# A change to a kernel

A Trainium2 kernel in raw Bass. Each change is traced through the code before it is run; then its result is given, and at the end why.

## The inputs

From the reference program:

~~~python
D_MODEL = 1024
BATCH = 1
SEQ = 256
DEPTH = 2
N_EVEN = (DEPTH + 1) // 2
N_ODD = DEPTH // 2
HEAD_DIM = 64
CONV_W = 3
A_W = D_MODEL // 2
B_W = D_MODEL - A_W
POOL_WINDOWS = (2, 4, 8, 16)
N_POOL = len(POOL_WINDOWS)
POOL_G = B_W // N_POOL
EV_IN_W = 3 * A_W + B_W
MIX_W = A_W + B_W
H_FOX = D_MODEL // (2 * HEAD_DIM)
H_MOBA = D_MODEL // (2 * HEAD_DIM)
H_ATT = H_FOX + H_MOBA
ATT_W = H_ATT * HEAD_DIM
OD_IN_W = 3 * ATT_W + H_FOX
ATTN_SCALE = HEAD_DIM ** -0.5
FOX_Q_BLOCK = 128
MOBA_BLOCK = 256
MOBA_TOPK = 3
MOBA_Q_CHUNK = 32
T5_BUCKETS = 32
T5_MAX_DIST = 128
FORGET_BIAS_INIT = 2.0
D_FF = 2816
RMS_EPS = 1e-6
GRID_W = 64
CTX_LEN = 256
N_MIXERS = 2
N_A = (DEPTH + 1) // 2
N_B = DEPTH // 2
MLA_HEADS = 8
QK_NOPE = 128
QK_ROPE = 64
V_DIM = 128
QK_DIM = QK_NOPE + QK_ROPE
Q_LORA = 384
KV_LORA = 256
ROPE_THETA = 10000.0
Q_BLOCK = 128
GM_CHUNK = 128
GM_GROUPS = 8
GM_HALF = 2 * D_MODEL
GM_GROUP_DIM = GM_HALF // GM_GROUPS
FFN_HIDDEN = 4 * D_MODEL
N_MOD = 6
def setup_inputs(seed=0):
    out = dict(first_inputs(seed))
    for name, value in second_inputs(seed + 1).items():
        if name != "x":
            out[name + "_2"] = value
    return out
def setup_inputs(seed=0):
    import zlib
    import numpy as np
    out = dict(_drawn_inputs(seed))
    spreads = {}
    factors = {'ffn_conv_b': 7.127,
     'ctx_2': 3.587,
     'norm_mix_g_2': 3.264,
     'mla_q_a_norm_2': 8.0,
     'mla_kv_a_norm_2': 8.0,
     'mla_q_norm_2': 8.0,
     'mla_k_norm_2': 8.0,
     'gm_ln_g_2': 5.544,
     'gm_ln_b_2': 24.295,
     'gm_bs_2': 5.722,
     'norm_ffn_g_2': 4.521}
    for name, (base, spread) in spreads.items():
        noise = np.random.default_rng([zlib.crc32(name.encode()), seed]).standard_normal(out[name].shape)
        drawn = base * np.exp(spread * noise) if base else spread * noise
        out[name] = jnp.asarray(drawn.astype(out[name].dtype))
    for name, factor in factors.items():
        out[name] = (out[name] * factor).astype(out[name].dtype)
    return out
~~~

## The kernel

This version passes the check below. Parts that the changes do not touch are left out, as marked.

~~~python
from contextlib import ExitStack
import concourse.bass as bass
from concourse import mybir
F32 = mybir.dt.float32
F32R = mybir.dt.float32r
ALU = mybir.AluOpType
ACT = mybir.ActivationFunctionType
AX = mybir.AxisListType
P = 128
S = 256
TT = S // P
D = 1024
# ... lines 13 to 16 left out
GMH = 2048
EPS = 1e-6
SLOTS = 4
# ... lines 20 to 30 left out
C_ID, C_U, C_MASK, C_TAB, C_COS, C_SIN = 0, 128, 384, 512, 576, 704
# ... lines 32 to 44 left out
class Aff:
    def __init__(self, c, reg=None, k=0):
        self.c, self.reg, self.k = c, reg, k
    def __add__(self, n):
        return Aff(self.c + n, self.reg, self.k)
    def __sub__(self, n):
        return self + (-n)
    def __mul__(self, n):
        return Aff(self.c * n, self.reg, self.k * n)
def val(x):
    if not isinstance(x, Aff):
        return x
    return x.c if x.reg is None else x.reg * x.k + x.c
def build(nc, I, out):
    ctx = ExitStack()
    with ctx:
# ... lines 61 to 70 left out
        side = sb("side", [P, SLOTS, 1024])
        acc = sb("acc", [P, 5, 1024])
# ... lines 73 to 75 left out
        st = sb("st", [P, 88])
# ... lines 77 to 83 left out
        rstd = sb("rstd", [P, 40])
        half = sb("half", [P, 8])
        rel = sb("rel", [33, 8])
        ps = [ctx.enter_context(nc.psum_tensor(f"ps{i}", [P, 512], F32)) for i in range(8)]
        ident = cst[:, C_ID:C_ID + P]
# ... lines 89 to 117 left out
        def add(src, kb, n, at=0):
            width.append(sum(k * m for _, k, m, _ in (src if isinstance(src, list) else [(0, kb, n, 0)])))
            straight[len(width) - 1] = src if isinstance(src, list) else [(src, kb, n, at)]
# ... lines 121 to 182 left out
        T_WO = len(width)
        for j in range(4):
            add(t_src(I["mla_wo_2"][0], 2), 2, D, j)
        T_RELU0 = add_paired(*relu_sources(0), R_STEPS)
        T_GMV = len(width)
        gm_w = I["gm_w_in_2"][0]
        gmv_v = kview(gm_w)
        for j in range(8):
            add(lambda j: gmv_v[:, 4 * (j % 2):4 * (j % 2) + 4, GMH + 512 * (j // 2):GMH + 512 * (j // 2) + 512],
                4, 512, j)
        GM_STEPS = GMH // 256
# ... lines 194 to 199 stand in the diff
        U_FFN1 = U_FFN0 + 16
        U_BC1 = U_FFN1 + 32
        U_RELU0 = U_BC1 + 3
        U_BC2 = U_RELU0 + 32
        U_GM = U_BC2 + 5
        U_BC3 = U_GM + 16
        raw_full = [sem(f"raw_full{i}") for i in range(SLOTS)]
        hi_done, lo_done, w_used = sem("hi_done"), sem("lo_done"), sem("w_used")
        side_full = [sem(f"side_full{i}") for i in range(SLOTS)]
        side_used = sem("side_used")
        in_h, in_cst, in_rows, in_small = sem("in_h"), sem("in_cst"), sem("in_rows"), sem("in_small")
# ... lines 211 to 215 left out
        xhi_done, xn_ready = sem("xhi_done"), sem("xn_ready")
        acc_zero, ada_done, ada_ps, mod_step, mod_ready = (
            sem("acc_zero"), sem("ada_done"), sem("ada_ps"), sem("mod_step"), sem("mod_ready"))
# ... lines 219 to 232 left out
        GM = group("gm", "v", "mu", "sq", "rstd", "norm", "gain", "vn", "ws_in", "ws_ps", "ws", "bs_in", "u", "vs", "m_ps",
                   "t", "prod", "ahi", "a_ready")
        block = ctx.enter_context(nc.Block())
        NORM = {n: k for k, n in enumerate(
            ["ev", "ffn0", "od", "ffn1", "ctx", "lat", "relu0", "gm", "relu1"])}
        H_READY = {"ffn0": 0, "od": 2, "ffn1": 4, "final": 6, "lat": 8, "relu0": 10, "gm": 12, "relu1": 14, "out": 16}
        RSTD = {n: k for k, n in enumerate(
            ["ev", "ffn0", "od", "ffn1", "ctx", "final", "lat", "relu0", "gm", "relu1"])}
        RCOL = dict({n: 2 * k for n, k in NORM.items()}, final=18)
        RESIDUAL = {n: k for k, n in enumerate(["ffn0", "od", "ffn1", "final", "relu0", "gm", "relu1", "out"])}
        MOD_COUNT = {"ctx": 1, "lat": 1, "relu0": 2, "gm": 3, "relu1": 4}
        @block.sync
        def _(sp):
# ... lines 246 to 254 left out
            def load_gated(layer, base):
# ... lines 256 to 259 left out
                with sp.Fori(0, LOOP1 - LOOP0) as i:
# ... lines 261 to 263 left out
                    for m, (src, k, n) in enumerate(views):
# ... lines 265 to 270 left out
            def load_paired(f, w, base, steps, loop0, loop1):
# ... lines 272 to 274 left out
                with sp.Fori(0, (loop1 - loop0) // 2) as i:
# ... lines 276 to 280 left out
                    for m, (src, k, n) in enumerate(views):
# ... lines 282 to 312 left out
            for t in range(T_GMV, T_GM):
                load(t)
            load_paired(f_src(gm_w), t_src(I["gm_w_out_2"][0], 2), T_GM, GM_STEPS, 2, 6)
# ... lines 316 to 326 left out
        def _(act):
            def split(t):
                t = t if isinstance(t, Aff) else Aff(t)
                if t.c >= N_TILES:
                    return
                s, w = t.c % SLOTS, width[t.c]
                act.wait_ge(raw_full[s], val(Aff(landed[t.c], t.reg, t.k * 16 // SLOTS)))
                if t.c >= SLOTS:
                    act.wait_ge(w_used, val(t - (SLOTS - 1)))
                nc.scalar.activation(w_hi[s][:, 0:w], raw[s][:, 0:w], ACT.Copy).then_inc(hi_done, 1)
            act.dma_start(cst[:, :], I["consts"][:, 0:C_ALL]).then_inc(in_cst, 16)
            def squares(name, src):
                for t in range(TT):
# ... lines 340 to 347 left out
                    nc.scalar.activation(junk, src[:, t, :], ACT.Square, accum_out=st[:, c:c + 1]).then_inc(sq_done, 1)
            def gains(name, gain, shift=None):
                k = NORM[name]
# ... lines 351 to 354 left out
                for i in range(4):
                    act.wait_ge(xt_ps, 4 * k + i + 1)
                    for m in range(2):
                        b = 2 * i + m
                        if shift is None:
                            last = nc.scalar.activation(xf[:, b, :], ps[i][:, m * S:m * S + S], ACT.Copy, scale=gain(b))
# ... lines 361 to 416 left out
            def gated(n, base):
                g = FFN[n]
                def step(j, par):
# ... lines 420 to 430 left out
                    nc.scalar.activation(a_hi[:, par * 512:par * 512 + 512], f_p, ACT.Copy).then_inc(g["ahi"], 1)
# ... lines 432 to 461 left out
            def at_exp(i):
                act.wait_ge(AT["max"], 2 * i + 2)
                src = at_s[:, i % 2, :] if i < FOX else ps[i % 2]
                for t, (c0, c1) in enumerate(SEG):
                    nc.scalar.activation(at_s[:, i % 2, c0:c1], src[:, c0:c1], ACT.Exp,
                                         bias=st[:, 32 + 4 * (i % 2) + t:33 + 4 * (i % 2) + t],
                                         accum_out=st[:, 34 + 4 * (i % 2) + t:35 + 4 * (i % 2) + t]).then_inc(AT["exp"], 1)
# ... lines 469 to 502 left out
            for t in range(KT):
                nc.scalar.activation(wk(KVL * t, KVL), kva[:, t, 0:KVL], ACT.Square, accum_out=st[:, 48 + t:49 + t]).then_inc(LA["lsq"], 1)
            for t in range(TT):
                nc.scalar.activation(wk(KT * KVL + QL * t, QL), cq[:, t, :], ACT.Square, accum_out=st[:, 52 + t:53 + t]).then_inc(LA["lsq"], 1)
            for t in range(KT):
                nc.scalar.activation(wk(KT * KVL + TT * QL + ROPE * t, ROPE), kva[:, t, KVL:], ACT.Square, accum_out=st[:, 64 + t:65 + t])\
# ... lines 509 to 524 left out
            def la_values(i):
# ... lines 526 to 529 left out
                for t in range(KT):
                    nc.scalar.activation(la_junk[:, NOPE * t:NOPE * t + NOPE], ps[t // 2][:, 256 * (t % 2):256 * (t % 2) + NOPE], ACT.Square,
                                         accum_out=st[:, 72 + t:73 + t]).then_inc(LA["a_sq"], 1)
                for t in range(TT):
                    nc.scalar.activation(la_junk[:, KT * NOPE + QKD * t:KT * NOPE + QKD * t + QKD], ps[2][:, QKD * t:QKD * t + QKD], ACT.Square,
                                         accum_out=st[:, 76 + t:77 + t]).then_inc(LA["a_sq"], 1)
# ... lines 536 to 545 left out
            for i in range(MH + 1):
# ... lines 547 to 551 left out
                if i < MH:
                    act.wait_ge(LA["max"], i + 1)
                    for t in range(TT):
                        nc.scalar.activation(la_p[:, t, :], ps[4 + t][:, :], ACT.Exp, scale=QKD ** -0.5,
                                             bias=st[:, 82 + t:83 + t], accum_out=st[:, 84 + t:85 + t]).then_inc(LA["exp"], 1)
# ... lines 557 to 564 left out
            def relu(n, base):
                g = RELU[n]
                def step(j, par):
                    f = j * 2 + (base - 1) if j.c else Aff(base)
                    act.wait_ge(w_used, val(f + 1))
                    nc.scalar.activation(r_r, ps[par][:, :], ACT.Relu).then_inc(g["relu"], 1)
                    split(f + 4)
                    act.wait_ge(g["sq"], val(j + 1))
                    nc.scalar.activation(a_hi[:, par * 512:par * 512 + 512], r_s[par], ACT.Copy).then_inc(g["ahi"], 1)
                    if j.c:
                        split(f + 5)
                for j in range(2):
                    step(Aff(j), j % 2)
                with act.Fori(0, 6) as i:
                    for m in range(2):
                        step(Aff(2 + m, i, 2), m)
                for j in range(14, R_STEPS):
                    step(Aff(j), j % 2)
            norm("relu0", h, lambda b: mod[:, 40 + b:41 + b], lambda b: mod[:, 32 + b:33 + b], late=T_RELU0 + 3)
            relu(0, T_RELU0)
            norm("gm", h, lambda b: mod[:, 24 + b:25 + b], lambda b: mod[:, 16 + b:17 + b], late=T_GMV + 3)
            gm_v = wk(0, 4096).rearrange("p (t d) -> p t d", t=TT)
# ... lines 587 to 596 stand in the diff
                    junk = ps[4 + c][:, :] if t else acc[:, 3 + c // 2, 512 * (c % 2):512 * (c % 2) + 512]
# ... lines 598 to 603 stand in the diff
                f = j * 2 + (T_GM - 1) if j.c else Aff(T_GM)
                act.wait_ge(w_used, val(f + 1))
                nc.scalar.activation(gm_u, ps[par][:, :], ACT.Gelu).then_inc(GM["u"], 1)
                split(f + 4)
                act.wait_ge(GM["prod"], val(j + 1))
                nc.scalar.activation(a_hi[:, par * 512:par * 512 + 512], gm_t[par], ACT.Copy).then_inc(GM["ahi"], 1)
                if j.c:
                    split(f + 5)
            act.wait_ge(GM["ws"], 2)
            for j in range(2):
                gm_step(Aff(j), j % 2)
            with act.Fori(0, 2) as i:
                for m in range(2):
                    gm_step(Aff(2 + m, i, 2), m)
            for j in range(6, GM_STEPS):
                gm_step(Aff(j), j % 2)
# ... lines 620 to 654 left out
        gm_v = wk(0, 4096).rearrange("p (t d) -> p t d", t=TT)
        gm_bs, gm_wst, gm_ws = wk(4096, 1024), wk(5120, 1024), wk(6144, 1024)
# ... lines 657 to 661 left out
        def _(dve):
            steps = [0]
            def chain(ins):
                steps[0] += 1
                ins.then_inc(dve_step, 1)
                dve.wait_ge(dve_step, steps[0])
            def split(t):
                t = t if isinstance(t, Aff) else Aff(t)
                if t.c >= N_TILES:
                    return
                s, w = t.c % SLOTS, width[t.c]
                dve.wait_ge(hi_done, val(t + 1))
                nc.vector.tensor_tensor(w_lo[s][:, 0:w], raw[s][:, 0:w], w_hi[s][:, 0:w].bitcast(F32), ALU.subtract)\
                    .then_inc(lo_done, 1)
            def scale(name, src):
                for t in range(TT):
                    dve.wait_ge(rstd_ready, 2 * RSTD[name] + t + 1)
                    c = RCOL[name] + t
                    nc.vector.tensor_scalar(hs[:, t, :], src[:, t, :], rstd[:, c:c + 1], None, ALU.mult).then_inc(hs_ready, 1)
            def take(name):
                k = NORM[name]
                for i in range(4):
# ... lines 684 to 686 left out
                    nc.vector.tensor_tensor(xn_lo3[:, 2 * i:2 * i + 2, :], xf[:, 2 * i:2 * i + 2, :],
                                            xn_hi3[:, 2 * i:2 * i + 2, :].bitcast(F32), ALU.subtract).then_inc(xn_ready, 1)
# ... lines 689 to 693 left out
            def residual(name, last, gate=None):
                for t in range(TT):
# ... lines 696 to 699 left out
                    for c in range(2):
                        hv = h[:, t, 512 * c:512 * c + 512]
                        part = ps[4 + 2 * t + c][:, :]
                        if gate is not None:
                            tmp = wk(6144 + 512 * c, 512)
                            chain(nc.vector.tensor_tensor(tmp, part, gate[:, 512 * c:512 * c + 512], ALU.mult))
# ... lines 706 to 708 left out
            def ada(s, slot, kb, also=None):
                s = s if isinstance(s, Aff) else Aff(s)
                tile = side[:, s.c % SLOTS, :]
                dve.wait_ge(side_full[s.c % SLOTS], val(Aff(16 * (s.c // SLOTS + 1), s.reg, s.k * 4)))
                if also is not None:
                    nc.vector.scalar_tensor_tensor(acc[:, also, :], tile, cs[:, bass.ds(val(kb + 8), 1)], acc[:, also, :],
                                                   ALU.mult, ALU.add)
                nc.vector.scalar_tensor_tensor(acc[:, slot, :], tile, cs[:, bass.ds(val(kb), 1)], acc[:, slot, :],
                                               ALU.mult, ALU.add).then_inc(side_used, 1)
# ... lines 718 to 720 left out
            def shift_cols(dst, sums, layer, comp):
                return nc.vector.tensor_tensor(mod[:, dst:dst + 8], sums, bias_cols(layer, comp), ALU.add)
            def gain_cols(dst, sums, layer, comp, g):
                chain(shift_cols(dst, sums, layer, comp))
                return nc.vector.scalar_tensor_tensor(mod[:, dst:dst + 8], mod[:, dst:dst + 8], 1.0, g, ALU.add, ALU.mult)
            def gate_rows(slot, banks, unit):
                dve.wait_ge(side_full[unit % SLOTS], 16 * (unit // SLOTS + 1))
                for c in range(2):
                    last = nc.vector.tensor_tensor(acc[:, slot, 512 * c:512 * c + 512], ps[banks[c]][:, :],
                                                   side[:, unit % SLOTS, 512 * c:512 * c + 512], ALU.add)
                last.then_inc(side_used, 1)
# ... lines 732 to 746 left out
            chain(nc.vector.tensor_tensor(ev_s0[:, :, 1:272], ev_u[:, :, 1:272], ev_u[:, :, 0:271], ALU.add))
            chain(nc.vector.tensor_tensor(ev_s1[:, :, 3:272], ev_s0[:, 1:4, 3:272], ev_s0[:, 1:4, 1:270], ALU.add))
            chain(nc.vector.tensor_tensor(ev_s0[:, 2:4, 7:272], ev_s1[:, 1:3, 7:272], ev_s1[:, 1:3, 3:268], ALU.add))
            chain(nc.vector.tensor_tensor(ev_s1[:, 2, 15:272], ev_s0[:, 3, 15:272], ev_s0[:, 3, 7:264], ALU.add))
            sums = [ev_s0[:, 0, :], ev_s1[:, 0, :], ev_s0[:, 2, :], ev_s1[:, 2, :]]
            for g in range(4):
                nc.vector.tensor_tensor(ev_p[:, g, 0:16], sums[g][:, 16:32], pool_tab[:, g, :], ALU.mult)
                last = nc.vector.scalar_tensor_tensor(ev_p[:, g, 16:S], sums[g][:, 32:272], 1.0 / (2 << g),
                                                      ev_u[:, g, 32:272], ALU.mult, ALU.subtract)
            chain(last)
            nc.vector.tensor_tensor(ev_p[:, :, 0:16], ev_p[:, :, 0:16], ev_u[:, :, 16:32], ALU.subtract).then_inc(EV["pool_ready"], 1)
            for m in range(2):
# ... lines 759 to 761 left out
                nc.vector.tensor_tensor(ev_cv[:, :, 2:258], ps[(3 + 3 * m) % 4][:, :].rearrange("p (b t) -> p b t", b=2),
                                        ev_c, ALU.mult).then_inc(EV["prod"], 1)
                split(t + 4)
                dve.wait_ge(EV["tap2"], 2 * m + 2)
                for tap, done in ((1, EV["tap1"]), (0, EV["conv"])):
                    for b in range(2):
                        av = ev_a[:, b * S:b * S + S]
                        nc.vector.scalar_tensor_tensor(av, ev_cv[:, b, tap:tap + S], col("ev_conv_w", 4 * tap + 2 * m + b),
                                                       av, ALU.mult, ALU.add).then_inc(done, 1)
# ... lines 771 to 777 left out
                nc.vector.tensor_tensor(ev_y, ps[(4 + 3 * m) % 4][:, :], ev_a, ALU.mult).then_inc(EV["y"], 1)
# ... lines 779 to 791 left out
            def gated(n, base):
                g = FFN[n]
                def step(j, par, units):
                    u = j * 4 + (base - 2) if j.c else Aff(base)
                    dve.wait_ge(g["a0"], val(j * 2 + 2))
                    for shift, done in ((1, g["tap"]), (2, g["conv"])):
                        for b in range(2):
                            av = f_a0[:, b, shift:S]
                            tap = 2 - shift
                            nc.vector.scalar_tensor_tensor(av, ps[0][:, b * S:b * S + S - shift],
                                                           vcol("ffn_conv_w", j * 2 + (n * 3 * FFB + tap * FFB + b)),
                                                           av, ALU.mult, ALU.add).then_inc(done, 1)
# ... lines 804 to 808 left out
                    nc.vector.tensor_tensor(f_p, ps[1][:, :], f_s, ALU.mult).then_inc(g["prod"], 1)
# ... lines 810 to 813 left out
                    if units:
                        kb = j - LOOP0
# ... lines 816 to 851 left out
            def at_scores(i):
# ... lines 853 to 865 left out
                for t, (c0, c1) in enumerate(SEG):
                    c = 32 + 4 * (i % 2) + t
                    nc.vector.tensor_reduce(st[:, c:c + 1], s[:, c0:c1], AX.X, ALU.max, negate=True).then_inc(AT["max"], 1)
# ... lines 869 to 875 left out
            nc.vector.scalar_tensor_tensor(zf[:, 1, :], zf[:, 2, :], 2.0, zf[:, 0, :], ALU.mult, ALU.subtract).then_inc(AT["nabs"], 1)
# ... lines 877 to 879 left out
            nc.vector.tensor_scalar(zf[:, 4, :], ps[6][:, 0:16], -1.0, None, ALU.mult).then_inc(AT["f"], 1)
            for j in range(8):
                split(T_QK + j + 4)
            dve.wait_ge(ada_ps, 1)
            g_mix = vec[:, ROW["norm_mix_g_2"]:ROW["norm_mix_g_2"] + 8]
            shift_cols(0, ps[7][:, 16:24], 0, 0)
            gain_cols(8, ps[7][:, 24:32], 0, 1, g_mix)
            shift_cols(16, ps[7][:, 0:8], 0, 0)
# ... lines 888 to 897 left out
            for i in range(HEADS):
                dve.wait_ge(AT["exp"], 2 * i + 2)
                c = 34 + 4 * (i % 2)
                nc.vector.reciprocal(st[:, 40:42], st[:, c:c + 2]).then_inc(AT["rec"], 1)
                dve.wait_ge(AT["rec"], i + 1)
                for t, (c0, c1) in enumerate(SEG):
                    nc.vector.tensor_scalar(at_s[:, i % 2, c0:c1], at_s[:, i % 2, c0:c1], st[:, 40 + t:41 + t], None, ALU.mult)\
# ... lines 905 to 917 left out
            dve.wait_ge(side_full[U_BC1 % SLOTS], 16 * (U_BC1 // SLOTS + 1))
            for t in range(TT):
                dve.wait_ge(rstd_ready, 2 * RSTD["final"] + t + 1)
                final = nc.vector.scalar_tensor_tensor(h[:, t, :], h[:, t, :], rstd[:, 18 + t:19 + t],
                                                       side[:, U_BC1 % SLOTS, :], ALU.mult, ALU.mult)
# ... lines 923 to 927 left out
            for t in range(KT):
                nc.vector.tensor_scalar(kva[:, t, 0:KVL], kva[:, t, 0:KVL], rstd[:, 20 + t:21 + t], None, ALU.mult)\
                    .then_inc(LA["lscaled"], 1)
            for t in range(TT):
                nc.vector.tensor_scalar(cq[:, t, :], cq[:, t, :], rstd[:, 24 + t:25 + t], None, ALU.mult).then_inc(LA["lscaled"], 1)
            dve.wait_ge(ada_ps, 2)
            g_ffn = vec[:, ROW["norm_ffn_g_2"]:ROW["norm_ffn_g_2"] + 8]
            shift_cols(32, ps[4][:, 0:8], 0, 3).then_inc(side_used, 1)
# ... lines 936 to 939 left out
            chain(nc.vector.tensor_tensor(la_kpe, kva[:, :, KVL:], pe_g[:, 1:2, :].to_broadcast([P, KT, ROPE]), ALU.mult))
            def turn(x):
                v = [y.rearrange("p t (a s c) -> p t a s c", a=2, s=2) for y in (x, la_rot, sin)]
                for s in range(2):
                    last = nc.vector.tensor_tensor(v[1][:, :, :, s, :], v[0][:, :, :, 1 - s, :], v[2][:, :, :, s, :], ALU.mult)
                chain(last)
                chain(nc.vector.tensor_tensor(x, x, cos, ALU.mult))
                return nc.vector.tensor_tensor(x, x, la_rot, ALU.add)
            chain(turn(la_kpe[:, TT:KT, :]))
# ... lines 949 to 955 left out
            def la_normed(i):
                dve.wait_ge(LA["a_rstd"], i + 1)
                for m in range(2):
                    kv2 = ps[m][:, :].rearrange("p (t d) -> p t d", t=2)
                    r = rstd[:, 28 + 2 * m:30 + 2 * m].unsqueeze(2).to_broadcast([P, 2, NOPE])
                    nc.vector.tensor_tensor(la_kn[:, 2 * m:2 * m + 2, 0:NOPE], kv2[:, :, 0:NOPE], r, ALU.mult)
                nc.vector.tensor_tensor(la_kn[:, :, NOPE:], la_kpe, rstd[:, 28:32].unsqueeze(2).to_broadcast([P, KT, ROPE]),
                                        ALU.mult).then_inc(LA["kn"], 1)
                for t in range(TT):
                    last = nc.vector.tensor_scalar(la_qn[:, t, :], ps[2][:, QKD * t:QKD * t + QKD], rstd[:, 32 + t:33 + t],
                                                   None, ALU.mult)
                chain(last)
                qpe = la_qn[:, :, NOPE:]
                chain(nc.vector.tensor_tensor(qpe, qpe, pe_g[:, 0:1, :].to_broadcast([P, TT, ROPE]), ALU.mult))
# ... lines 970 to 972 left out
            for i in range(MH + 1):
# ... lines 974 to 976 left out
                if i < MH:
                    dve.wait_ge(LA["s_ps"], i + 1)
                    for t in range(TT):
                        last = nc.vector.tensor_reduce(st[:, 80 + t:81 + t], ps[4 + t][:, :], AX.X, ALU.max, negate=True)
                    chain(last)
                    nc.vector.tensor_scalar(st[:, 82:84], st[:, 80:82], QKD ** -0.5, None, ALU.mult).then_inc(LA["max"], 1)
# ... lines 983 to 988 left out
                if i < MH:
                    dve.wait_ge(LA["exp"], 2 * i + 2)
                    nc.vector.reciprocal(st[:, 86:88], st[:, 84:86]).then_inc(LA["rec"], 1)
                    dve.wait_ge(LA["rec"], i + 1)
                    for t in range(TT):
                        nc.vector.tensor_scalar(la_p[:, t, :], la_p[:, t, :], st[:, 86 + t:87 + t], None, ALU.mult)\
# ... lines 995 to 1000 left out
            def relu(n, base):
                g = RELU[n]
                def step(j, par, units):
                    f = j * 2 + (base - 1) if j.c else Aff(base)
                    dve.wait_ge(g["relu"], val(j + 1))
                    nc.vector.tensor_tensor(r_s[par], r_r, r_r, ALU.mult).then_inc(g["sq"], 1)
                    split(f + 4)
                    dve.wait_ge(g["ahi"], val(j + 1))
                    c = slice(par * 512, par * 512 + 512)
                    nc.vector.tensor_tensor(a_lo[:, c], r_s[par], a_hi[:, c].bitcast(F32), ALU.subtract).then_inc(g["a_ready"], 1)
                    if units:
                        kb = j - 2
                        for c in range(4):
                            ada(kb * 4 + (U_RELU0 + c), c, kb)
# ... lines 1015 to 1020 left out
                else:
                    dve.wait_ge(ada_ps, 6)
                    gate_rows(1, (2, 3), U_BC3)
                with dve.Fori(0, 4) as i:
                    for m in range(2):
                        step(Aff(2 + m, i, 2), m, n == 0)
                with dve.Fori(0, 2) as i:
                    for m in range(2):
                        step(Aff(10 + m, i, 2), m, False)
                for j in range(14, R_STEPS):
                    step(Aff(j), j % 2, False)
            norm("relu0", h, late=T_RELU0 + 3)
            relu(0, T_RELU0)
            residual("gm", T_GMV - 1, acc[:, 4, :])
            dve.wait_ge(ada_ps, 3)
# ... lines 1036 to 1050 stand in the diff
            nc.vector.tensor_scalar(st[:, 58:60], st[:, 56:58], -1.0 / GMH, None, ALU.mult).then_inc(GM["mu"], 1)
            dve.wait_ge(GM["mu"], 1)
            dve.wait_ge(GM["sq"], 8)
# ... lines 1054 to 1075 stand in the diff
                                        gm_bs[:, bass.ds(val(j * P), P)].unsqueeze(1).to_broadcast([P, 4, P]), ALU.add)\
# ... lines 1077 to 1104 stand in the diff
            norm("relu1", h, late=T_RELU1 + 3)
            relu(1, T_RELU1)
            residual("out", N_TILES - 1, acc[:, 1, :])
        @block.tensor
        def _(pe):
            def parts(s, c, n):
                return w_hi[s][:, c:c + n], w_lo[s][:, c:c + n]
            def f_tile(t, bank, fresh=None):
                t = t if isinstance(t, Aff) else Aff(t)
                pe.wait_ge(lo_done, val(t + 1))
                for b in range(2):
                    o = ps[bank][:, b * S:b * S + S]
                    for k in range(KB):
                        if fresh is not None and b == 0 and k % 2 == 0:
                            pe.wait_ge(xn_ready, 4 * NORM[fresh] + k // 2 + 1)
# ... lines 1120 to 1124 left out
            def t_tile(t, blocks, first, last, x=(a_hi3, a_lo3), free=True, bank0=4, n=D, done=None, ends=False, fresh=None):
                t = t if isinstance(t, Aff) else Aff(t)
                pe.wait_ge(lo_done, val(t + 1))
                cuts = [(c, min(512, n - c)) for c in range(0, n, 512)]
                order = [(m, tt) for m in range(len(blocks)) for tt in range(TT)]
                if ends:
                    order.sort(key=lambda step: step[1])
                for at, (m, tt) in enumerate(order):
                    k = blocks[m]
                    if fresh is not None and tt == 0 and k % 2 == 0:
                        pe.wait_ge(xn_ready, 4 * NORM[fresh] + k // 2 + 1)
                    xh, xl = (y[:, k, tt * P:tt * P + P] for y in x)
                    begin, end = first and m == 0, last and m == len(blocks) - 1
                    for x_part, w_part in ((xh, 0), (xh, 1), (xl, 0)):
                        for c, (c0, cn) in enumerate(cuts):
                            w = parts(t.c % SLOTS, m * n + c0, cn)[w_part]
                            o = ps[bank0 + len(cuts) * tt + c][:, 0:cn]
                            ins = nc.tensor.matmul(o, x_part, w, start=begin and x_part is xh and w_part == 0,
                                                   stop=end and x_part is xl)
                    if ends and at == len(blocks) - 1:
                        ins.then_inc(tok0_done, 1)
                if free:
                    ins.then_inc(w_used, 1)
                elif done is not None:
                    ins.then_inc(done, 1)
            def norm(name):
                k = NORM[name]
                for t in range(TT):
                    pe.wait_ge(hs_ready, 2 * k + t + 1)
                    for b in range(KB):
                        c = (b % 2) * S + t * P
                        last = nc.tensor.transpose(ps[b // 2][:, c:c + P], hs[:, t, b * P:b * P + P], ident)
                        if t == TT - 1 and b % 2 == 1:
                            last.then_inc(xt_ps, 1)
            def columns(slot, bank, c0):
                for b in range(8):
                    last = nc.tensor.matmul(ps[bank][:, c0 + b:c0 + b + 1], acc[:, slot, b * P:b * P + P], ones[:, 0:1],
                                            start=True, stop=True)
                return last
# ... lines 1164 to 1171 left out
            for r in range(ROW_TILES):
                n = min(P, N_ROWS - r * P)
                last = nc.tensor.transpose(ps[4][:, r * P:r * P + n], stage[0:n, r, :], ident[0:n, 0:n])
            last.then_inc(vec_ps, 1)
            free = {4: (EV["pool"], 1), 5: (EV["pool"], 2), 6: (EV["gate"], 1), 7: (EV["prod"], 1)}
            for m in range(8):
                if m in free:
                    pe.wait_ge(*free[m])
                f_tile(T_EV + m, m % 4, fresh="ev" if m == 0 else None)
# ... lines 1181 to 1191 left out
            for j in range(4):
                if j < 3:
                    pe.wait_ge(EV["a_ready"], j + 1)
                t_tile(T_EVO + j, (2 * j, 2 * j + 1), j == 0, j == 3, ends=j == 3)
# ... lines 1196 to 1200 left out
            def gated(n, base):
                g = FFN[n]
                def f_step(j):
# ... lines 1204 to 1206 left out
                    f_tile(u, 0, fresh=f"ffn{n}" if j.c == 0 else None)
# ... lines 1208 to 1210 left out
                def t_step(j, par, first=False, last=False):
                    pe.wait_ge(g["a_ready"], val(j + 1))
                    w = j * 4 + (base + 4) if j.c < G_STEPS - 1 else Aff(base + 4 * G_STEPS - 2)
                    t_tile(w, (2 * par,), first, False)
                    t_tile(w + 1, (2 * par + 1,), False, last, ends=last)
# ... lines 1216 to 1233 left out
            pe.wait_ge(xn_ready, 4 * NORM["od"] + 4)
# ... lines 1235 to 1249 left out
            pe.wait_ge(side_used, U_FFN1)
            for c in range(4):
                last = columns(c, 7, 8 * c)
            last.then_inc(ada_ps, 1)
# ... lines 1254 to 1281 left out
            for j in range(4):
                t_tile(T_V + j, (2 * j, 2 * j + 1), j == 0, j == 3, x=(xn_hi3, xn_lo3))
            pe.wait_ge(AT["v_sb"], 4)
            for i in range(HEADS):
                pe.wait_ge(AT["p"], 2 * i + 2)
                pv = at_s[:, i % 2, :]
                for b in range(3):
                    last = nc.tensor.transpose(ps[2 + i % 2][:, b * P:b * P + P], pv[:, b * P:b * P + P], ident)
# ... lines 1290 to 1300 left out
            for j in range(4):
                t_tile(T_ODO + j, (2 * j, 2 * j + 1), j == 0, j == 3, ends=j == 3)
            norm("ffn1")
            gated(1, T_FFN1)
            xn = (xn_hi3, xn_lo3)
            kv_tile = dict(x=xn, n=KVL + ROPE)
            pe.wait_ge(xn_ready, 4 * NORM["ctx"] + 4)
            t_tile(T_LA, range(4), True, False, free=False, bank0=0, **kv_tile)
            t_tile(T_LA + 1, range(4, 8), False, True, free=False, bank0=0, done=LA["a_ps"], **kv_tile)
            pe.wait_ge(LA["kv_sb"], 2)
            norm("lat")
            t_tile(T_LA, range(4), True, False, bank0=6, fresh="lat", **kv_tile)
            t_tile(T_LA + 1, range(4, 8), False, True, bank0=6, fresh="lat", **kv_tile)
            t_tile(T_LA + 2, range(4), True, False, x=xn, bank0=4, n=QL)
            t_tile(T_LA + 3, range(4, 8), False, True, x=xn, bank0=4, n=QL)
            pe.wait_ge(side_used, U_BC1)
# ... lines 1317 to 1319 left out
            columns(1, 4, 0)
            columns(2, 4, 8).then_inc(ada_ps, 1)
            pe.wait_ge(LA["lscaled"], 6)
            for b in range(2):
                for t in range(KT):
                    nc.tensor.transpose(ps[6 + b][:, t * P:t * P + P], kva[:, t, b * P:b * P + P], ident)
            for b in range(3):
                if b == 2:
                    pe.wait_ge(mod_ready, 2)
                for t in range(TT):
                    c = S * (b % 2) + t * P
                    last = nc.tensor.transpose(ps[5 - b // 2][:, c:c + P], cq[:, t, b * P:b * P + P], ident)
# ... lines 1332 to 1352 left out
            def la_transpose(i):
                pe.wait_ge(LA["kn"], i + 1)
                for t in range(KT):
                    nc.tensor.transpose(ps[3][:, t * P:t * P + P], la_kn[:, t, 0:NOPE], ident)
                    nc.tensor.transpose(ps[0][0:ROPE, t * P:t * P + P], la_kn[:, t, NOPE:], ident)
                pe.wait_ge(LA["qpe"], i + 1)
                for t in range(TT):
                    nc.tensor.transpose(ps[1][:, t * P:t * P + P], la_qn[:, t, 0:NOPE], ident)
                    last = nc.tensor.transpose(ps[1][0:ROPE, S + t * P:S + t * P + P], la_qn[:, t, NOPE:], ident)
# ... lines 1362 to 1372 left out
            def la_weights(i):
# ... lines 1374 to 1376 left out
                for k in range(KT):
                    for t in range(TT):
                        c = (k % 2) * S + t * P
                        last = nc.tensor.transpose(ps[6 + k // 2][:, c:c + P], la_p[:, t, k * P:k * P + P], ident)
# ... lines 1381 to 1402 left out
            for j in range(4):
                t_tile(T_WO + j, (2 * j, 2 * j + 1), j == 0, j == 3, ends=j == 3)
            def relu(n, base):
                g = RELU[n]
                def f_step(j, par):
                    if j.c >= 2:
                        pe.wait_ge(g["relu"], val(j - 1))
                    f_tile(j * 2 + (base - 1) if j.c else Aff(base), par, fresh=f"relu{n}" if j.c == 0 else None)
                def t_step(j, par, first=False, last=False):
                    pe.wait_ge(g["a_ready"], val(j + 1))
                    w = j * 2 + (base + 2) if j.c < R_STEPS - 1 else Aff(base + 2 * R_STEPS - 1)
                    t_tile(w, (2 * par, 2 * par + 1), first, last, ends=last)
                f_step(Aff(0), 0)
                f_step(Aff(1), 1)
                if n == 1:
                    rows(1, (2, 3)).then_inc(ada_ps, 1)
                t_step(Aff(0), 0, first=True)
                with pe.Fori(0, 6) as i:
                    for m in range(2):
                        j = Aff(2 + m, i, 2)
                        f_step(j, m)
                        t_step(j - 1, 1 - m)
                for j in range(14, R_STEPS):
                    f_step(Aff(j), j % 2)
                    t_step(Aff(j - 1), (j - 1) % 2)
                t_step(Aff(R_STEPS - 1), 1, last=True)
            norm("relu0")
# ... lines 1430 to 1449 stand in the diff
                f_tile(j * 2 + (T_GM - 1) if j.c else Aff(T_GM), par)
            def gm_mix(j, par):
                pe.wait_ge(GM["vs"], val(j + 1))
                if j.c >= 2:
                    pe.wait_ge(GM["t"], val(j - 1))
                for b in range(2):
                    for t in range(TT):
                        c = (2 * b + t) * P
                        last = nc.tensor.matmul(ps[2 + par][:, c:c + P], gm_vs[:, t, b * P:b * P + P],
                                                gm_wst[:, bass.ds(val(j * P), P)], start=True, stop=True)
                last.then_inc(GM["m_ps"], 1)
            def gm_t_step(j, par, first=False, last=False):
# ... lines 1462 to 1468 stand in the diff
            gm_mix(Aff(1), 1)
            gm_t_step(Aff(0), 0, first=True)
            with pe.Fori(0, 2) as i:
                for m in range(2):
                    j = Aff(2 + m, i, 2)
                    gm_u(j, m)
                    gm_mix(j, m)
                    gm_t_step(j - 1, 1 - m)
            for j in range(6, GM_STEPS):
                gm_u(Aff(j), j % 2)
                gm_mix(Aff(j), j % 2)
                gm_t_step(Aff(j - 1), (j - 1) % 2)
            gm_t_step(Aff(GM_STEPS - 1), 1, last=True)
            pe.wait_ge(side_used, U_BC3)
            columns(0, 3, 0).then_inc(ada_ps, 1)
# ... lines 1484 to 1486 left out
        def _(pool):
            done = [0]
            def chain(ins):
                done[0] += 1
                ins.then_inc(pool_step, 1)
                pool.wait_ge(pool_step, done[0])
            def root(c0, n, parts):
                at = c0
                for c, m, count in parts:
                    chain(nc.gpsimd.tensor_scalar(rs[:, at:at + m], st[:, c:c + m], 1.0 / count, EPS, ALU.mult, ALU.add))
                    at += m
                return nc.gpsimd.tensor_tensor(rstd[:, c0:c0 + n], rs[:, c0:c0 + n], half[:, 0:n], ALU.pow)
# ... lines 1499 to 1503 left out
            def side_load(s, src, free=None):
                s = s if isinstance(s, Aff) else Aff(s)
                if s.c >= SLOTS:
                    pool.wait_ge(side_used, val(s - (SLOTS - 1)) if free is None else free)
                pool.dma_start(side[:, s.c % SLOTS, :], src).then_inc(side_full[s.c % SLOTS], 16)
            def ada_view(layer, comp, kb):
                v = I["ada_w_2"][layer].rearrange("(k p) (c n) -> p k c n", p=P, c=6)
                return v[:, bass.ds(val(kb), 1), comp, :].rearrange("p k n -> p (k n)")
            def side_loop(u0, layer, comp0, n_comp, trips):
                per = SLOTS // n_comp
                with pool.Fori(0, trips) as i:
                    for m in range(SLOTS):
                        s = Aff(u0 + SLOTS + m, i, SLOTS)
                        pool.wait_ge(side_used, val(s - (SLOTS - 1)))
                        kb = pool.snap(val(Aff(per + m // n_comp, i, per)))
                        pool.dma_start(side[:, s.c % SLOTS, :], ada_view(layer, comp0 + m % n_comp, kb))\
                            .then_inc(side_full[s.c % SLOTS], 16)
# ... lines 1521 to 1523 left out
            chain(nc.gpsimd.memset(rel[:, :], 1.0))
# ... lines 1525 to 1544 left out
            for t, (c0, c1) in enumerate(SEG):
# ... lines 1546 to 1552 left out
            pool.wait_ge(xt_ps, 4 * NORM["ffn1"] + 4)
# ... lines 1554 to 1565 left out
            for i in range(MH):
                pool.wait_ge(LA["a_sq"], 6 * i + 6)
                chain(nc.gpsimd.tensor_tensor(rs[:, 28:32], st[:, 72:76], st[:, 64:68], ALU.add))
                chain(nc.gpsimd.tensor_scalar(rs[:, 28:32], rs[:, 28:32], 1.0 / QKD, EPS, ALU.mult, ALU.add))
                chain(nc.gpsimd.tensor_scalar(rs[:, 32:34], st[:, 76:78], 1.0 / QKD, EPS, ALU.mult, ALU.add))
                nc.gpsimd.tensor_tensor(rstd[:, 28:34], rs[:, 28:34], half[:, 0:6], ALU.pow).then_inc(LA["a_rstd"], 1)
# ... lines 1572 to 1575 left out
            side_load(U_BC2, bias_row(1, 2))
            for c, name in enumerate(("gm_ln_g_2", "gm_ln_b_2")):
                side_load(U_BC2 + 1 + c, I[name][0, 0:1024].partition_broadcast(P))
            pool.wait_ge(h_ready, H_READY["gm"] + 2)
            pool.dma_start(gm_ws.rearrange("p (g q) -> p g q", g=8), I["gm_ws_2"][0].rearrange("g p q -> p g q")).then_inc(GM["ws_in"], 16)
            row_rstd("gm")
            for c, name in enumerate(("gm_ln_g_2", "gm_ln_b_2")):
                side_load(U_BC2 + 3 + c, I[name][0, 1024:2048].partition_broadcast(P))
            pool.wait_ge(mod_ready, 3)
            nc.gpsimd.memset(acc[:, 0:2, :], 0.0).then_inc(acc_zero, 1)
            pool.wait_ge(xn_ready, 4 * NORM["gm"] + 4)
            pool.dma_start(gm_bs, I["gm_bs_2"][0].rearrange("g p -> (g p)").partition_broadcast(P)).then_inc(GM["bs_in"], 16)
            pool.wait_ge(GM["norm"], 1)
            root(36, 2, [(60, 2, GMH)]).then_inc(GM["rstd"], 1)
            for c in range(SLOTS):
                side_load(U_GM + c, ada_view(1, 4 + c % 2, c // 2))
            side_loop(U_GM, 1, 4, 2, 3)
# ... lines 1593 to 1652 left out
~~~

## The check

Each version is built for the chip and then run in the instruction-level simulator with its race detector on. The run must end, and the outputs must be finite and agree with the reference within bounds. A version can fail by a data race, a semaphore race, a deadlock, NaN or inf, wrong values, a read of memory that it has not written, or a refusal by the build. The simulator fills memory that was never written with NaN and refuses most reads of bytes that still belong to an earlier tile.

## Change 1, to the kernel above

~~~diff
--- before.py
+++ after.py
@@ -194,6 +194,7 @@
         T_GM = add_paired(f_src(gm_w), t_src(I["gm_w_out_2"][0], 2), GM_STEPS)
         T_RELU1 = add_paired(*relu_sources(1), R_STEPS)
         N_TILES = len(width)
+        GM_BANK = [6, 0, 2, 4]
         LOOP0, LOOP1 = 2, 10
         TRIPS = (LOOP1 - LOOP0) // 2
         U_FFN0 = 0
@@ -587,10 +588,11 @@
             for c in range(4):
                 act.wait_ge(w_used, T_GMV + 2 * c + 2)
                 for t in range(TT):
-                    nc.scalar.activation(gm_v[:, t, 512 * c:512 * c + 512], ps[2 * c + t][:, :], ACT.Gelu,
+                    nc.scalar.activation(gm_v[:, t, 512 * c:512 * c + 512], ps[GM_BANK[c] + t][:, :], ACT.Gelu,
                                          accum_out=st[:, 48 + 4 * t + c:49 + 4 * t + c]).then_inc(GM["v"], 1)
-                split(T_GMV + 2 * c + 4)
-                split(T_GMV + 2 * c + 5)
+                if c < 3:
+                    split(T_GMV + 2 * c + 4)
+                    split(T_GMV + 2 * c + 5)
             for t in range(TT):
                 act.wait_ge(GM["mu"], 1)
                 for c in range(4):
@@ -598,6 +600,8 @@
                     nc.scalar.activation(junk, gm_v[:, t, 512 * c:512 * c + 512], ACT.Square,
                                          bias=st[:, 58 + t:59 + t], accum_out=st[:, 64 + 4 * t + c:65 + 4 * t + c])\
                         .then_inc(GM["sq"], 1)
+            split(T_GMV + 10)
+            split(T_GMV + 11)
             gm_u = wk(6144, 512)
             gm_t = [acc[:, 4, 512 * m:512 * m + 512] for m in range(2)]
             def gm_step(j, par):
@@ -1036,15 +1040,17 @@
             g_mix1 = vec[:, ROW["norm_mix_g_2"] + 8:ROW["norm_mix_g_2"] + 16]
             g_ffn1 = vec[:, ROW["norm_ffn_g_2"] + 8:ROW["norm_ffn_g_2"] + 16]
             shift_cols(16, ps[3][:, 0:8], 1, 0)
+            shift_cols(32, ps[3][:, 16:24], 1, 3)
             gain_cols(24, ps[3][:, 8:16], 1, 1, g_mix1).then_inc(mod_ready, 1)
             norm("gm", h, late=T_GMV + 3)
             dve.wait_ge(ada_ps, 4)
-            shift_cols(32, ps[6][:, 0:8], 1, 3)
             gate_rows(2, (4, 5), U_BC2)
+            split(T_GMV + 4)
+            split(T_GMV + 5)
             dve.wait_ge(GM["ws_ps"], 1)
             for c in range(2):
-                nc.vector.tensor_copy(gm_wst[:, 512 * c:512 * c + 512], ps[c][:, :]).then_inc(GM["ws"], 1)
-            for j in range(8):
+                nc.vector.tensor_copy(gm_wst[:, 512 * c:512 * c + 512], ps[2 + c][:, :]).then_inc(GM["ws"], 1)
+            for j in range(2, 6):
                 split(T_GMV + j + 4)
             dve.wait_ge(GM["v"], 8)
             chain(nc.vector.tensor_reduce(st[:, 56:58], st[:, 48:56].rearrange("p (t c) -> p t c", t=TT), AX.X, ALU.add))
@@ -1054,22 +1060,30 @@
             nc.vector.tensor_reduce(st[:, 60:62], st[:, 64:72].rearrange("p (t c) -> p t c", t=TT), AX.X, ALU.add)\
                 .then_inc(GM["norm"], 1)
             dve.wait_ge(GM["rstd"], 1)
-            def gm_norm(c):
-                vv = [gm_v[:, t, 1024 * c:1024 * c + 1024] for t in range(TT)]
+            def gm_norm(q):
+                vv = [gm_v[:, t, 512 * q:512 * q + 512] for t in range(TT)]
+                units = [U_BC2 + 1 + 2 * (q // 2) + m for m in range(2)]
+                gain, shift = (side[:, u % SLOTS, 512 * (q % 2):512 * (q % 2) + 512] for u in units)
+                for u in units:
+                    dve.wait_ge(side_full[u % SLOTS], 16 * (u // SLOTS + 1))
                 for t in range(TT):
-                    last = nc.vector.tensor_scalar(vv[t], vv[t], st[:, 58 + t:59 + t], rstd[:, 36 + t:37 + t], ALU.add, ALU.mult)
-                chain(last)
-                for m, op in enumerate((ALU.mult, ALU.add)):
-                    u = U_BC2 + 1 + 2 * c + m
-                    dve.wait_ge(side_full[u % SLOTS], 16 * (u // SLOTS + 1))
-                    for t in range(TT):
-                        last = nc.vector.tensor_tensor(vv[t], vv[t], side[:, u % SLOTS, :], op)
+                    last = nc.vector.scalar_tensor_tensor(vv[t], vv[t], st[:, 58 + t:59 + t], gain, ALU.add, ALU.mult)
+                if q % 2:
                     last.then_inc(side_used, 1)
-                    dve.wait_ge(side_used, u + 1)
+                    dve.wait_ge(side_used, units[0] + 1)
+                else:
+                    chain(last)
+                for t in range(TT):
+                    last = nc.vector.scalar_tensor_tensor(vv[t], vv[t], rstd[:, 36 + t:37 + t], shift, ALU.mult, ALU.add)
+                if q % 2:
+                    last.then_inc(side_used, 1)
+                    dve.wait_ge(side_used, units[1] + 1)
+                else:
+                    chain(last)
             gm_norm(0)
             def gm_slice(j):
                 return nc.vector.tensor_copy(gm_vs, gm_v[:, :, bass.ds(val(j * 256), 256)]).then_inc(GM["vs"], 1)
-            def gm_step(j, par, more=True):
+            def gm_step(j, par, blocks=(), more=True):
                 f = j * 2 + (T_GM - 1) if j.c else Aff(T_GM)
                 dve.wait_ge(GM["m_ps"], val(j + 1))
                 nc.vector.tensor_tensor(gm_t[par].rearrange("p (b q) -> p b q", b=4), ps[2 + par][:, :].rearrange("p (b q) -> p b q", b=4),
@@ -1077,28 +1091,36 @@
                     .then_inc(GM["t"], 1)
                 if more:
                     gm_slice(j + 1)
+                dve.wait_ge(GM["t"], val(j + 1))
+                for kb in blocks[:-1]:
+                    for c in range(2):
+                        ada(kb * 2 + (U_GM + c), c, kb)
                 split(f + 4)
-                dve.wait_ge(GM["t"], val(j + 1))
                 dve.wait_ge(GM["u"], val(j + 1))
                 nc.vector.tensor_tensor(gm_t[par], gm_t[par], gm_u, ALU.mult).then_inc(GM["prod"], 1)
                 dve.wait_ge(GM["ahi"], val(j + 1))
                 c = slice(par * 512, par * 512 + 512)
                 nc.vector.tensor_tensor(a_lo[:, c], gm_t[par], a_hi[:, c].bitcast(F32), ALU.subtract).then_inc(GM["a_ready"], 1)
-                for c in range(2):
-                    ada(j * 2 + (U_GM + c), c, j)
+                for kb in blocks[-1:]:
+                    for c in range(2):
+                        ada(kb * 2 + (U_GM + c), c, kb)
                 if j.c:
                     split(f + 5)
             gm_slice(Aff(0))
+            split(T_GMV + 10)
+            split(T_GMV + 11)
+            dve.wait_ge(GM["bs_in"], 16)
+            gm_step(Aff(0), 0)
             gm_norm(1)
-            dve.wait_ge(GM["bs_in"], 16)
+            gm_step(Aff(1), 1)
+            gm_norm(2)
+            gm_norm(3)
             dve.wait_ge(acc_zero, 4)
-            for j in range(2):
-                gm_step(Aff(j), j % 2)
             with dve.Fori(0, 2) as i:
                 for m in range(2):
-                    gm_step(Aff(2 + m, i, 2), m)
+                    gm_step(Aff(2 + m, i, 2), m, (Aff(m, i, 2),))
             for j in range(6, GM_STEPS):
-                gm_step(Aff(j), j % 2, j + 1 < GM_STEPS)
+                gm_step(Aff(j), j % 2, [Aff(2 * j - 8), Aff(2 * j - 7)], j + 1 < GM_STEPS)
             residual("relu1", T_RELU1 - 1, acc[:, 2, :])
             dve.wait_ge(ada_ps, 5)
             gain_cols(40, ps[3][:, 0:8], 1, 4, g_ffn1).then_inc(mod_ready, 1)
@@ -1430,20 +1452,23 @@
             relu(0, T_RELU0)
             pe.wait_ge(side_used, U_BC2)
             columns(0, 3, 0)
-            columns(1, 3, 8).then_inc(ada_ps, 1)
+            columns(1, 3, 8)
+            columns(3, 3, 16).then_inc(ada_ps, 1)
             norm("gm")
-            columns(3, 6, 0)
             rows(2, (4, 5)).then_inc(ada_ps, 1)
-            pe.wait_ge(GM["ws_in"], 16)
-            pe.wait_ge(xn_ready, 4 * NORM["gm"] + 4)
-            for g in range(8):
-                last = nc.tensor.transpose(ps[g // 4][:, (g % 4) * P:(g % 4) * P + P], gm_ws[:, g * P:g * P + P], ident)
-            last.then_inc(GM["ws_ps"], 1)
-            pe.wait_ge(GM["ws"], 2)
-            pe.wait_ge(side_used, U_BC2 + 1)
             for c in range(4):
+                if c == 3:
+                    pe.wait_ge(side_used, U_BC2 + 1)
+                if c == 2:
+                    pe.wait_ge(GM["ws"], 2)
                 for m in range(2):
-                    t_tile(T_GMV + 2 * c + m, range(4 * m, 4 * m + 4), m == 0, m == 1, x=xn, bank0=2 * c, n=512)
+                    t_tile(T_GMV + 2 * c + m, range(4 * m, 4 * m + 4), m == 0, m == 1, x=xn, bank0=GM_BANK[c], n=512,
+                           fresh="gm" if c == 0 else None)
+                if c == 0:
+                    pe.wait_ge(GM["ws_in"], 16)
+                    for g in range(8):
+                        last = nc.tensor.transpose(ps[2 + g // 4][:, (g % 4) * P:(g % 4) * P + P], gm_ws[:, g * P:g * P + P], ident)
+                    last.then_inc(GM["ws_ps"], 1)
             def gm_u(j, par):
                 if j.c >= 2:
                     pe.wait_ge(GM["u"], val(j - 1))
@@ -1462,7 +1487,7 @@
                 pe.wait_ge(GM["a_ready"], val(j + 1))
                 w = j * 2 + (T_GM + 2) if j.c < GM_STEPS - 1 else Aff(T_GM + 2 * GM_STEPS - 1)
                 t_tile(w, (2 * par, 2 * par + 1), first, last, ends=last)
-            pe.wait_ge(GM["v"], 2)
+            pe.wait_ge(GM["v"], 4)
             gm_u(Aff(0), 0)
             gm_u(Aff(1), 1)
             gm_mix(Aff(0), 0)
~~~

### Trace

1. Hunks in order.
 - GM_BANK = [6,0,2,4] is added.
 - ACT: value chunks read banks 6/7, 0/1, 2/3, 4/5, and the splits of T_GMV+10 and +11 move behind the squares.
 - DVE: `shift_cols(32, ps[3][:, 16:24], 1, 3)` moves before norm "gm". Splits +4/+5 come before the `ws` copies, +6..+9 after them, +10/+11 later. The copies read ps[2], ps[3].
 - `gm_norm` becomes four 512-wide quarters with fused ops, interleaved with `gm_step`. The ada work moves to steps 2..7.
 - PE: columns(3) goes into bank 3. The weight transposes sit in banks 2/3 between chunks 0 and 1. Chunk waits change, and `GM["v"]` is awaited at 4 instead of 2.

2. Does the moved column sum have valid input and a clean bank? `pe.wait_ge(side_used, U_BC2)` stands before all three `columns` calls, so acc slot 3 is complete. The increment of ada_ps to 3 is now on the last of them, and DVE waits for 3. Columns 16:24 of bank 3 are disjoint from 0:16, and each one is a single start/stop matmul, so cleared bits lose nothing. The next writer of bank 3 is norm("gm"), which waits for hs_ready. That comes from DVE after `gain_cols`, whose chain waits for a DVE op later than both shifts. mod[32:40] was relu0's shift. ACT read it before relu0's matmuls, and ada_ps 3 follows those.

3. Is bank 6/7 free for chunk 0? Its last readers are the residual "gm" ops. norm("gm") on PE waits for hs_ready, which derives from the h those ops wrote. `fresh="gm"` makes k=0,2 wait for xn_ready +1,+2, and k=4,6 (second tile) for +3,+4. All four takes are therefore done after chunk 0, which also means ACT has read ps[0..3]. That covers the transposes into 2/3 and chunk 1 into 0/1, although the explicit xn_ready wait was removed.

4. Weight transposes: `pe.wait_ge(GM["ws_in"], 16)` is kept. DVE waits for ws_ps 1 and copies ps[2] and ps[3]. Chunk 2 writes 2/3 only after `pe.wait_ge(GM["ws"], 2)`. Chunk 3 writes 4/5 after side_used 84, with U_BC2 = 83 (0, 16, 48, 51, 83, 88, 104). That increment is on the second op of `gate_rows`, the reader of 4/5. No engine pair shares a bank unordered here.

5. Can the split order deadlock?
 - ACT chunk 0 waits for w_used T_GMV+2, then splits +4, +5. Chunk 1 splits +6, +7 and chunk 2 splits +8, +9.
 - DVE takes +4, +5 before waiting for ws_ps. PE issues the transposes right after chunk 0, with no need of those splits.
 - PE chunk 2 needs lo_done T_GMV+5 and +6, which are already issued. Chunk 3 needs +7 and +8, which DVE handles after the copies.
 - DVE's +9 needs only ACT chunk 2. It then waits for v 8, which ACT reaches because its chunk 3 performs no split.
 - ACT's +10, +11 follow the squares. Those need mu, which DVE issues before asking for hi_done of +10. The cycle does not form, and tile order stays ascending on both engines.

6. `pe.wait_ge(GM["v"], 4)`: chunks 0 and 1 give four increments, so banks 0/1 have been read before gm_u(0) and gm_u(1). These tiles are T_GM = T_GMV+8 and +9, already split. gm_mix(0) goes to bank 2 after vs 1, which follows v 8. Squares write ps[4..7] as junk for t=1, but v 8 precedes mu. gm_t_step(0) writes 4..7 only after a_ready 1, which follows sq 8.

7. Junk for t=0 covers acc slots 3 and 4. Slot 3 was read by columns(3) and slot 4 by residual "gm", both complete before mu. gm_t lies in slot 4 and is written after sq 8.

8. gm_norm values: (v + (−mean))·gain, then ·rstd + shift. This equals the former ((v−mean)·rstd)·gain + shift. Each op has two SBUF tensors and a [P,1] scalar, which scalar_tensor_tensor takes, all starting at partition 0. Does the second op see the first? Even q uses chain. Odd q waits for side_used units[0]+1, met by that very op: 85 for q=1, 87 for q=3. The shift ops reach 86 and 88. DVE is the incrementer in the printed uses.

9. Side slots: unit 84 (slot 0) is last read by q=1's first op, and unit 88's load waits for side_used 85. Unit 85: the load of 89 waits for 86. Units 86/87: the loads of 90/91 wait for 87/88. Loads of 86/87 need only 83 and 84, so gm_norm(2) does not wait in a circle.

10. Slices against quarters: step 0 takes slice 1 (columns 256:512), inside q=0. Step 1 takes slice 2 (512:768) after gm_norm(1). Step 2 takes slice 3, and step 3 takes slice 4 (1024:1280) after gm_norm(2). The last slice, 7, is in q=3. gm_vs is rewritten only after m_ps j+1.

11. Early gm_step(0): bs_in is waited for, and that DMA precedes Pool's wait for GM norm. u 1 needs ACT's Gelu after w_used T_GM+1 and ws 2; gm_u overlays gm_ws, whose readers ws_ps already closed. mix(1) needs vs 2, issued inside step 0 before the u wait. t_step(0) uses T_GM+2 = T_GMV+10, split by DVE before step 0. Step 1's split T_GM+6 needs w_used T_GM+3, reached through a_ready 1. Progress holds.

12. ada coverage: the loop gives kb 0,1 (i=0) and 2,3 (i=1). Step 6 gives 4,5 and step 7 gives 6,7. Units are 88..103, ending at side_used 104 = U_BC3. side_full for unit 88 is 16·23 = 368 and +16 per trip; unit 96 needs 400. Pool's loop supplies 4 + 12 units. The first ada follows `dve.wait_ge(acc_zero, 4)`.

13. Are two accumulations into one slot ordered? The Trainium skill's VectorE page says that DRAIN does not make a same-engine read-after-write safe. In step 6, block 4 follows the wait for t 7, later than block 3. Block 5 follows the wait for ahi 7, which ACT gives after prod 7, a DVE op behind block 4. Block 6 follows t 8. Block 7 follows ahi 8. Each pair is covered.

14. End: columns(0, 3, 0) waits for 104, which follows the t 8 read of bank 3. mod[32:40] for relu1 is written before mod_ready 4. The helper bodies `rows` and `take` are partly left out and keep their calls.

15. No fault was found in the printed lines. The riskiest new access is the transposes into banks 2/3 without their own xn_ready wait. It is closed by `fresh="gm" if c == 0`, with `if c == 2: pe.wait_ge(GM["ws"], 2)` closing the later reuse. The forecast is a pass.

Verdict before the run: it passes the check (chance of passing: 88 in 100).

### Result

The version passed the check.

## Why change 1 passed

A near version failed with a data race:

~~~text
RaceCondition: Single-core race (core 0)
READ(acc) without proper synchronization with prior op WRITE(acc) which is DVE instruction #971, but this READ is only synchronized with DVE instructions through #969.
Prior Instruction I-3501 : DVE TensorScalarPtr out=[dt.float32@acc_set:[[5120, 128], [1, 1024]]] in=[dt.float32@side_set+2048:[[4096, 128], [1, 1024]], dt.float32@cs_set:R[DVE_tmp_3506][[16, 128], [1, 1]], dt.float32@acc_set:[[5120, 128], [1, 1024]]] op0=AluOpType.mult reverse0=False op1=AluOpType.add reverse1=False apply_transpose=False is_tensor_scalar_addr=False is_scalar_tensor_tensor=True is_tensor_tensor_scan=False negate_second_output=False  update:S[side_used]++1
[cut]
~~~

From that version to this one:

~~~diff
--- before.py
+++ after.py
@@ -1092,9 +1092,9 @@
                 if more:
                     gm_slice(j + 1)
+                dve.wait_ge(GM["t"], val(j + 1))
                 for kb in blocks[:-1]:
                     for c in range(2):
                         ada(kb * 2 + (U_GM + c), c, kb)
                 split(f + 4)
-                dve.wait_ge(GM["t"], val(j + 1))
                 dve.wait_ge(GM["u"], val(j + 1))
                 nc.vector.tensor_tensor(gm_t[par], gm_t[par], gm_u, ALU.mult).then_inc(GM["prod"], 1)
~~~

The order that could most easily break is between two `ada` accumulations into one `acc` slot at the seam between the loop and step 6. The trip for block 3 ends with its two `ada` calls, then `split(f + 5)`. Step 6 has two blocks, so block 4 runs early through `for kb in blocks[:-1]`. Between them, `dve.wait_ge(GM["m_ps"], ...)` and the split's `hi_done` wait name other engines.

In this version `dve.wait_ge(GM["t"], val(j + 1))` stands before that loop. It waits for the `gm_t` op of the same step, a DVE op issued after block 3, so block 3's writes are complete.

The near version placed the wait after the loop. Its message names a write of `acc` slot 0 (offset 0), reading `side_set+2048` with a register-held `cs` column. That fits side slot 2, c = 0, an odd block of the loop: likely block 3, unit 94. The unnamed reader is likely block 4's slot 0 op. The reader was synchronized only through #969, while the write is #971.

The deciding rule is that, for the checker, a read-after-write between two Vector instructions needs a wait or an explicit drain between the two; the skill's VectorE page says that the DRAIN after every DVE op does not make it safe. The message shows that the checker enforces it. Blocks 5 and 7 are covered by `ahi`, and block 6 by t 8.

On a chip. No chip run of this version is shown, and a pass in the simulator leaves that open.

The trace in hindsight. The forecast was right. Step 13 decided it: it asked whether two accumulations into one slot are ordered and found "block 4 follows the wait for t 7, later than block 3", the very wait the near version had too late. Step 15 named the bank 2/3 transposes as riskiest instead. One reason in step 5 is false: ACT reaches v 8 whether or not chunk 3 splits, because in the ACT loop both `GM["v"]` increments of a chunk stand before its `split` calls; the step's conclusion that no cycle forms still holds. The numbers hold: unit starts 83, 88 and 104, the side_full values 368 and 400, and the waits 85 to 88 all recount. Steps 3 and 14 lean on partly omitted bodies (`take`, `residual`, `rows`). The result settles for the checker the split order of step 5, the bank reuse of steps 3 to 6 and the early steps of step 11.

To carry over. When work that accumulates into one buffer is moved earlier within a Vector step, check for each consecutive pair, the one across a loop's exit included, that between the write and the next read lies an explicit drain or a wait on the increment of the write or of a later Vector instruction, directly or through another engine's increment that follows it (as `ahi` follows `prod`).
